# A change to a kernel

A Trainium2 kernel in raw Bass. Each change is traced through the code before it is run; then its result is given, and at the end why.

## The inputs

From the reference program:

~~~python
D_MODEL = 1024
BATCH = 1
SEQ = 512
DEPTH = 2
GRID_W = 64
CTX_LEN = 256
EPS = 1e-6
POOL_WINDOWS = (2, 4, 8, 16)
N_POOL_GROUPS = 4
POOL_GROUP_DIM = D_MODEL // 8
POOL_WIDTH = N_POOL_GROUPS * POOL_GROUP_DIM
N_FOURIER_HEADS = 4
FOURIER_HEAD_DIM = D_MODEL // 8
FOURIER_WIDTH = N_FOURIER_HEADS * FOURIER_HEAD_DIM
PF_WIDTH = POOL_WIDTH + FOURIER_WIDTH
HEAD_DIM = 128
N_Q_HEADS = D_MODEL // HEAD_DIM
N_KV_HEADS = 2
GQA_GROUP = N_Q_HEADS // N_KV_HEADS
Q_WIDTH = N_Q_HEADS * HEAD_DIM
KV_WIDTH = N_KV_HEADS * HEAD_DIM
QKV_WIDTH = Q_WIDTH + 2 * KV_WIDTH
Q_BLOCK = 128
ROPE_THETA = 10000.0
ROPE_PAIRS = HEAD_DIM // 4
D_FF = 2816
CONV_W = 3
N_MOD = 6
N_EVEN = (DEPTH + 1) // 2
N_ODD = DEPTH // 2
kernel_name = 'hybrid_pool_fourier_gqa_dit_prefix'
_drawn_inputs = setup_inputs
def setup_inputs(seed: int = 0) -> dict:
    key = jax.random.key(seed)
    ks = jax.random.split(key, 24)
    f32 = jnp.float32
    nrm = lambda k, shape, s: jax.random.normal(k, shape, f32) * s
    D = D_MODEL
    return {
        'x': nrm(ks[0], (BATCH, SEQ, D), 1.0),
        'c': nrm(ks[1], (BATCH, D), 1.0),
        'ctx': nrm(ks[2], (BATCH, CTX_LEN, D), 1.0),
        'c_ctx': nrm(ks[3], (D,), 1.0),
        'ada_w': nrm(ks[4], (DEPTH, D, N_MOD * D), 0.5 * D ** -0.5),
        'ada_b': nrm(ks[5], (DEPTH, N_MOD * D), 0.01),
        'norm1_g': 1.0 + nrm(ks[6], (DEPTH, D), 0.02),
        'norm2_g': 1.0 + nrm(ks[7], (DEPTH, D), 0.02),
        'pf_w_in': nrm(ks[8], (N_EVEN, D, PF_WIDTH), D ** -0.5),
        'pool_w': nrm(ks[9], (N_EVEN, N_POOL_GROUPS, POOL_GROUP_DIM, POOL_GROUP_DIM), POOL_GROUP_DIM ** -0.5),
        'pool_scale': 1.0 + nrm(ks[10], (N_EVEN, POOL_WIDTH), 0.1),
        'fourier_w': nrm(ks[11], (N_EVEN, N_FOURIER_HEADS, FOURIER_HEAD_DIM, FOURIER_HEAD_DIM), FOURIER_HEAD_DIM ** -0.5),
        'pf_w_out': nrm(ks[12], (N_EVEN, PF_WIDTH, D), PF_WIDTH ** -0.5),
        'attn_w_qkv': nrm(ks[13], (N_ODD, D, QKV_WIDTH), D ** -0.5),
        'q_norm_g': 1.0 + nrm(ks[14], (N_ODD, HEAD_DIM), 0.02),
        'k_norm_g': 1.0 + nrm(ks[15], (N_ODD, HEAD_DIM), 0.02),
        'attn_w_o': nrm(ks[16], (N_ODD, Q_WIDTH, D), Q_WIDTH ** -0.5),
        'ffn_w_up': nrm(ks[17], (DEPTH, D, 2 * D_FF), D ** -0.5),
        'ffn_conv_w': nrm(ks[18], (DEPTH, CONV_W, 2 * D_FF), CONV_W ** -0.5),
        'ffn_conv_b': nrm(ks[19], (DEPTH, 2 * D_FF), 0.01),
        'ffn_w_down': nrm(ks[20], (DEPTH, D_FF, D), D_FF ** -0.5),
        'final_g': 1.0 + nrm(ks[21], (D,), 0.02),
    }
def setup_inputs(seed=0):
    import zlib
    import numpy as np
    out = dict(_drawn_inputs(seed))
    spreads = {}
    factors = {'ctx': 5.46,
     'ada_b': 3.967,
     'norm1_g': 8.0,
     'norm2_g': 6.721,
     'pool_scale': 2.69,
     'q_norm_g': 8.0,
     'k_norm_g': 8.0,
     'ffn_conv_b': 8.0,
     'final_g': 2.737}
    for name, (base, spread) in spreads.items():
        noise = np.random.default_rng([zlib.crc32(name.encode()), seed]).standard_normal(out[name].shape)
        drawn = base * np.exp(spread * noise) if base else spread * noise
        out[name] = __import__('jax').numpy.asarray(drawn.astype(out[name].dtype))
    for name, factor in factors.items():
        out[name] = (out[name] * factor).astype(out[name].dtype)
    return out
~~~

## The kernel

This version passes the check below. Parts that the changes do not touch are left out, as marked.

~~~python
from contextlib import ExitStack
import concourse.bass as bass
import numpy as np
from concourse import mybir
F32 = mybir.dt.float32
F32R = mybir.dt.float32r
BF16 = mybir.dt.bfloat16
ALU = mybir.AluOpType
ACT = mybir.ActivationFunctionType
AX_X = mybir.AxisListType.X
P = 128
D = 1024
KT = D // P
L = 512
C = 256
T = L + C
FF = 2816
FT = FF // P
GROUPS = (8, 8, 6)
NH, NKV, DH = 8, 2, 128
GQA = NH // NKV
GRID_W = 64
EPS = 1e-6
BW = 1024
RAW, RING = 2, 4
LAG = 3
PAD = 8
UL, UC, UW = PAD, PAD + L + 2 * PAD, L + C + 4 * PAD
STREAMS = ((0, 0, L), (1, L, T))
LATENT = STREAMS[:1]
def numbered(names, start=0):
    return {n: start + i for i, n in enumerate(names)}
def plan():
# ... lines 34 to 46 left out
        units += [("q", h)] + ([("ss", 1 + h)] if h else [])
    units += [("ss", 9)]
    n = NH * 4
    for i in range(n + LAG + 1):
        units += [("s", i)] * (i < n) + [("t", i - LAG)] * (LAG <= i < n + LAG)
        if i >= LAG + 4 and (i - LAG) % 4 == 0:
            units += [("pv", (i - LAG) // 4 - 1)]
    units += [("o", m) for m in range(KT)] + ["n3"] + ffn(1) + ["n4"]
    splits = (["ab"] + [("h", 0, k) for k in range(KT)] + [ ("u", 0), ("u", 1), ("va", 0), ("vb", 0), ("u", 2),
              ("va", 1), ("vb", 1), ("u", 3), ("va", 2), ("vb", 2), ("va", 3), ("vb", 3)]
              + [("pool", g) for g in range(4)] + ["dft0", "dft1", "dftc"] + [("y", g) for g in range(4)]
              + [("h", 1, k) for k in range(KT)] + [("g", 0, p) for p in range(FT)]
              + [("h", 2, k) for k in range(KT)] + [("k", 0), "v0", ("k", 1), "v1"] + [("q", h) for h in range(NH)])
    for i in range(LAG, n + LAG + 1):
        splits += [("t", i - LAG)] * (i < n + LAG)
        if i >= LAG + 4 and (i - LAG) % 4 == 0:
            splits += [("pv", (i - LAG) // 4 - 1)]
    splits += [("h", 3, k) for k in range(KT)] + [("g", 1, p) for p in range(FT)]
    return numbered(blocks), numbered(units), numbered(splits), heads
BLK, UNIT, SPLIT, HEADS = plan()
NB = len(BLK)
SHIFT = (0, 24, 48, 72)
GATE = {("mixer", 0): 16, ("ffn", 0): 40, ("mixer", 1): 64, ("ffn", 1): 88}
def kind(unit_name):
    return unit_name if isinstance(unit_name, str) else unit_name[0]
FREED = {n for name, n in UNIT.items() if kind(name) in ("pin", "out", "up", "down", "o")}
ADA_UP, ADA_DOWN = (40, 64, 80), 56
BOTH = 64
def dots_after(t, both=None):
    return 2 * (t + 1) if (t < BOTH if both is None else both) else BOTH + t + 1
def freed_before(n):
    return 1 + sum(m in FREED for m in range(n % 4, n, 4))
V_ADAB, V_N1, V_N2, V_FG = 0, 96, 112, 128
V_PS, V_QG, V_KG, V_EDGE = 136, 140, 141, 142
V_CONV = V_EDGE + 64
NORM_G = (V_N1, V_N2, V_N1 + KT, V_N2 + KT)
NVEC = V_CONV + 4 * 2 * FT
M_MODS = NVEC
M_GAIN = M_MODS + 192
M_ACC = M_GAIN + 64
M_STAT = M_ACC + 8
M_EPS = M_STAT + 16
M_EPSQ = M_EPS + 1
M_QS = M_EPSQ + 1
M_ONES = M_QS + 4 * NH
NSMALL = M_ONES + P
T_COS, T_SIN, T_ID, T_CONV = 0, L, 2 * L, 2 * L + P
NTAB = T_CONV + 4 * 2 * FT
def program(nc, xt, cvec, wstream, adaw, vecs, tabs, out):
    with ExitStack() as ctx:
        def sb(name, shape, dt=F32):
            return ctx.enter_context(nc.sbuf_tensor(name, shape, dt))
        def sem(name):
            return ctx.enter_context(nc.semaphore(name))
# ... lines 101 to 103 left out
        w_hi, w_lo = sb("w_hi", [P, RING, BW], F32R), sb("w_lo", [P, RING, BW], F32R)
        w_raw = sb("w_raw", [P, RAW, BW])
        uv_hi, uv_lo = sb("uv_hi", [P, T + BW], F32R), sb("uv_lo", [P, T + BW], F32R)
        ada_raw = sb("ada_raw", [P, 2 * BW])
        junk = sb("junk", [P, BW], BF16)
        cond = sb("cond", [P, 2 * BW])
        scratch = sb("scratch", [P, 4 * UW])
        small = sb("small", [P, NSMALL])
        psum = ctx.enter_context(nc.psum_tensor("psum", [P, 4, BW], F32))
        x_landed = [sem(f"x_landed{i}") for i in range(4)]
        vecs_landed, cond_landed = sem("vecs_landed"), sem("cond_landed")
        tabs_landed = sem("tabs_landed")
        w_landed = [sem(f"w_landed{i}") for i in range(RAW)]
        ada_landed = [sem(f"ada_landed{i}") for i in range(2)]
        rot_landed = [sem(f"rot_landed{i}") for i in range(2)]
        out_stored = sem("out_stored")
        w_hi_ready, w_lo_ready = sem("w_hi_ready"), sem("w_lo_ready")
        dft_block_used = sem("dft_block_used")
        unit_ready = sem("unit_ready")
        unit_free = [sem(f"unit_free{i}") for i in range(4)]
        hi_ready, lo_ready = sem("hi_ready"), sem("lo_ready")
        cond_ready, dots_ready, mods_ready = sem("cond_ready"), sem("dots_ready"), sem("mods_ready")
        gain_ready, rms_ready, rstd_ready, scaled = sem("gain_ready"), sem("rms_ready"), sem("rstd_ready"), sem("scaled")
        squared, square_used, sumsq_added = sem("squared"), sem("square_used"), sem("sumsq_added")
# ... lines 128 to 134 left out
        def view(buf, at, n):
            return buf[:, at:at + n]
# ... lines 137 to 164 left out
        def slot(n):
            return psum[:, n % 4, :]
        def col(buf, i):
            return buf[:, bass.ds(i, 1)]
        def tile3(buf, i):
            return buf[:, bass.ds(i, 1), :].rearrange("p o n -> p (o n)")
# ... lines 171 to 193 left out
        block = ctx.enter_context(nc.Block())
        @block.sync
        def _(sp):
            sp.wait_ge(cond_landed, 16)
            for b in range(RAW):
                sp.dma_start(w_raw[:, b, :], wstream[b]).then_inc(w_landed[b], 16)
            for q in range(4):
                sp.wait_ge(dots_ready, 2 + 4 * q)
                sp.dma_start(x[:, 2 * q:2 * q + 2, :], xt[:, 2 * q:2 * q + 2, :]).then_inc(x_landed[q], 16)
            with sp.Fori(1, NB // RAW) as i:
                for b in range(RAW):
                    sp.wait_ge(w_lo_ready, i * RAW + (b + 1 - RAW))
                    sp.dma_start(w_raw[:, b, :], wstream[bass.ds(i * RAW + b, 1)].rearrange("o p n -> p (o n)")).then_inc(w_landed[b], 16)
            for b in range(NB // RAW * RAW, NB):
                sp.wait_ge(w_lo_ready, b + 1 - RAW)
                sp.dma_start(w_raw[:, b % RAW, :], wstream[b]).then_inc(w_landed[b % RAW], 16)
        @block.gpsimd
        def _(pool):
            nc.gpsimd.memset(ones, 1.0).then_inc(eps_ready, 1)
            nc.gpsimd.memset(eps, EPS).then_inc(eps_ready, 1)
            nc.gpsimd.memset(eps_q, DH * EPS).then_inc(eps_ready, 1)
            def lo_part(slot_, wait):
                pool.wait_ge(w_hi_ready, wait)
                nc.gpsimd.tensor_tensor(w_lo[:, slot_, :], w_raw[:, slot_ % RAW, :], w_hi[:, slot_, :].bitcast(F32),
                                        ALU.subtract).then_inc(w_lo_ready, 1)
            with pool.Fori(0, NB // RING) as i:
                for j in range(RING):
                    lo_part(j, i * RING + (j + 1))
            for b in range(NB // RING * RING, NB):
                lo_part(b % RING, b + 1)
        @block.scalar
        def _(act):
            act.dma_start(cond[:, :], cvec).then_inc(cond_landed, 16)
            def w_split(b, i=None):
                s, turns = b % RING, 0 if i is None else i * (RING // RAW)
                act.wait_ge(w_landed[s % RAW], (b // RAW + 1) * 16 + (0 if i is None else i * (16 * RING // RAW)))
                nc.scalar.activation(w_hi[:, s, :], w_raw[:, s % RAW, :], ACT.Copy).then_inc(w_hi_ready, 1)
            def w_next(b):
                if b + RING - 1 >= NB:
                    return
                if b >= 1:
                    act.wait_ge(*used_at(b - 1))
                w_split(b + RING - 1)
            def ada_load(t, i=None, waits=True, both=None):
                if waits:
                    n = dots_after(t - 2, both)
                    act.wait_ge(dots_ready, n if i is None else i * (4 * (1 + both)) + n)
                src = adaw[t] if i is None else adaw[bass.ds(i * 4 + t, 1)].rearrange("o p n -> p (o n)")
                act.dma_start(ada_raw[:, (t % 2) * BW:(t % 2 + 1) * BW], src).then_inc(ada_landed[t % 2], 16)
            def unit(name):
                act.wait_ge(unit_ready, UNIT[name] + 1)
            def rms(n, streams):
                unit(f"n{n}")
                if n == 0:
                    act.wait_ge(eps_ready, 3)
                end = streams[-1][2]
                nc.scalar.activation(tile_[3][:, 0:end], slot(UNIT[f"n{n}"])[:, 0:end], ACT.Sqrt,
                                     bias=eps, scale=1.0 / D).then_inc(rms_ready, 1)
            def h_hi_parts(n, streams):
                act.wait_ge(gain_ready, n + 1)
                for k in range(KT):
                    act.wait_ge(scaled, KT * n + k + 1)
                    for s, a, e in streams:
                        ins = nc.scalar.activation(h_hi[:, k, a:e], tile_[k % 2][:, a:e], ACT.Identity,
                                                   bias=mods[:, SHIFT[n] + k, s:s + 1])
                    ins.then_inc(hi_ready, 1)
            ada_load(0, waits=False)
            ada_load(1, waits=False)
            act.dma_start(small[:, 0:NVEC], vecs).then_inc(vecs_landed, 16)
            act.wait_ge(cond_landed, 16)
            for s in range(2):
                nc.scalar.activation(cond[:, s * BW:(s + 1) * BW], cond[:, s * BW:(s + 1) * BW], ACT.Silu).then_inc(cond_ready, 1)
            def x_square(k):
                act.wait_ge(x_landed[k // 2], 16)
                if k >= 2:
                    act.wait_ge(square_used, k - 1)
                nc.scalar.activation(tile_[k % 2], x[:, k, :], ACT.Square).then_inc(squared, 1)
            def ab_hi():
                unit("ab")
                for z in range(2):
                    ins = nc.scalar.activation(ab[0][:, :, z * P:(z + 1) * P],
                                               slot(UNIT["ab"])[:, z * L:(z + 1) * L].rearrange("p (h c) -> p h c", h=4), ACT.Copy)
                ins.then_inc(hi_ready, 1)
            for t in range(2, 18):
                ada_load(t)
                if t < 4:
                    w_split(t - 2)
                if 5 <= t < 13:
                    x_square(t - 5)
                if t == 13:
                    w_split(2)
                    w_next(0)
                if t == 14:
                    rms(0, STREAMS)
                if t == 15:
                    ab_hi()
            h_hi_parts(0, STREAMS)
            def v_hi(kind, h):
                n = UNIT[(kind, h)]
                unit((kind, h))
                t0, nt = (0, 4) if kind == "va" else (4, 2)
                nc.scalar.activation(vv[0][:, t0:t0 + nt, h, :],
                                     slot(n)[:, 0:nt * C].rearrange("p (t c) -> p t c", t=nt), ACT.Copy).then_inc(hi_ready, 1)
            def u_hi(h):
                w_next(BLK[("four", h)])
                unit(("four", h))
                if h >= 1:
                    unit(("vb", h - 1))
                nc.scalar.activation(u_part[0], slot(UNIT[("four", h)])[:, 0:T], ACT.Copy).then_inc(hi_ready, 1)
            def u_copy(g):
                w_next(BLK[("pin", g)])
                unit(("pin", g))
                if g == 0:
                    act.wait_ge(pads_ready, 2)
                if g >= 2:
                    act.wait_ge(lo_ready, SPLIT[("pool", g - 2)] + 1)
                n = UNIT[("pin", g)]
                nc.scalar.activation(upad[g % 2][:, UL:UL + L], slot(n)[:, 0:L], ACT.Copy).then_inc(u_copied, 1)
                nc.scalar.activation(upad[g % 2][:, UC:UC + C], slot(n)[:, L:T], ACT.Copy).then_inc(unit_free[n % 4], 1)
            def pool_hi(g):
                if g == 0:
                    unit(("pin", 3))
                act.wait_ge(pooled, g + 1)
                nc.scalar.activation(h_hi[:, g, 0:L], upad[g % 2][:, UL:UL + L], ACT.Copy)
                nc.scalar.activation(h_hi[:, g, L:T], upad[g % 2][:, UC:UC + C], ACT.Copy).then_inc(hi_ready, 1)
            ada = iter(range(18, 48))
            def ada_loads(n):
                for _ in range(n):
                    t = next(ada, None)
                    if t is not None:
                        ada_load(t)
            u_hi(0); u_copy(0); ada_loads(2); u_hi(1); ada_loads(2)
            v_hi("va", 0); v_hi("vb", 0); u_hi(2); ada_loads(2)
            v_hi("va", 1); v_hi("vb", 1); u_hi(3); ada_loads(2)
            v_hi("va", 2); v_hi("vb", 2); u_copy(1); ada_loads(2)
            v_hi("va", 3); v_hi("vb", 3); ada_loads(2)
            pool_hi(0); u_copy(2)
            pool_hi(1); u_copy(3)
            w_next(BLK["c0"])
# ... lines 333 to 350 left out
            def trunk_squares(n, first_unit, m, i=None):
                nn, end = first_unit + m, T if n <= 2 else L
                turn = lambda step, v: v if i is None else i * step + v
                act.wait_ge(unit_free[nn % 4], turn(1, freed_before(nn) + 1))
                act.wait_ge(sumsq_added, turn(4, (KT + 1) * (n - 1) + 1 + m))
                nc.scalar.activation(tile_[m % 2][:, 0:end], tile3(x, turn(4, m))[:, 0:end], ACT.Square).then_inc(squared, 1)
            def out_phase(first_block, first_unit, n, ada_tiles=None):
                with act.Fori(0, KT // 4) as i:
                    for j in range(4):
                        act.wait_ge(unit_ready, i * 4 + (first_unit + j))
                        w_split(first_block + j + RING - 1, i)
                        if ada_tiles is not None:
                            ada_load(ada_tiles + j, i, both=True)
                        if n is not None:
                            trunk_squares(n, first_unit, j, i)
            ada_loads(2)
            out_phase(BLK[("out", 0)], UNIT[("out", 0)], 1, 32)
            def ffn(l, streams):
                end = streams[-1][2]
# ... lines 370 to 478 left out
            def exps(i):
                act.wait_ge(max_ready, i + 1)
                if i >= 4:
                    unit(("t", i - 4))
                nc.scalar.activation(probs[i % 4], slot(UNIT[("s", i)])[:, 0:T], ACT.Exp, bias=stat[:, i % 4, 0:1],
                                     scale=q_scale[:, i:i + 1], accum_out=stat[:, i % 4, 1:2]).then_inc(exp_ready, 1)
            def t_hi(i):
                unit(("t", i))
                h, qt = i // 4, i % 4
                if qt == 0 and h >= 2:
                    unit(("pv", h - 2))
                nc.scalar.activation(pt[0][:, h % 2, :, qt * P:(qt + 1) * P],
                                     slot(UNIT[("t", i)])[:, 0:T].rearrange("p (k q) -> p k q", k=6), ACT.Copy).then_inc(hi_ready, 1)
            n = NH * 4
            for i in range(n + LAG + 1):
                if 1 <= i <= n:
                    exps(i - 1)
                if LAG <= i < n + LAG:
                    t_hi(i - LAG)
                if i >= LAG + 4 and (i - LAG) % 4 == 0:
                    h = (i - LAG) // 4 - 1
                    unit(("pv", h))
                    nc.scalar.activation(qo[0][:, h, :], slot(UNIT[("pv", h)])[:, 0:L], ACT.Copy).then_inc(hi_ready, 1)
# ... lines 502 to 511 left out
        def _(pe):
            def claim(n, i=None):
                if i is not None:
                    pe.wait_ge(unit_free[n % 4], i + freed_before(n))
                elif n >= 4:
                    pe.wait_ge(*released(n - 4))
            def claim_ahead(n):
                for m in range(n - 4, n):
                    if m not in FREED:
                        pe.wait_ge(*released(m))
            def weights(b, i=None):
                pe.wait_ge(w_lo_ready, b + 1 if i is None else i * RING + (b + 1))
            def mm3(dst, w, a, start, stop):
                nc.tensor.matmul(dst, w[0], a[0], start=start, stop=False)
                nc.tensor.matmul(dst, w[0], a[1], start=False, stop=False)
                return nc.tensor.matmul(dst, w[1], a[0], start=False, stop=stop)
            def wtile(b, k, m=P):
                return [w[:, b % RING, k * m:(k + 1) * m] for w in (w_hi, w_lo)]
            def ones_sum(n, src, spans, start=True, stop=True):
                for a, e in spans:
                    ins = nc.tensor.matmul(slot(n)[:, a:e], ones, src[:, a:e], start=start, stop=stop)
                return ins
            spans = lambda streams: [(a, e) for _, a, e in streams]
            def out_tile(n, b, src, ks, streams, parts=None, i=None, per_k=None):
                claim(n, i)
                weights(b, i)
                for kx, k in enumerate(ks):
                    if per_k is not None:
                        pe.wait_ge(lo_ready, per_k(kx))
                    for a, e in spans(streams):
                        ins = mm3(slot(n)[:, a:e], wtile(b, kx), [s[:, k, a:e] for s in src], kx == 0, kx == len(ks) - 1)
                ins.then_inc(unit_ready, 1)
            def pair_tiles(n, b, src, ks, streams, i=None, per_k=None):
                for kx, k in enumerate(ks):
                    if per_k is not None:
                        pe.wait_ge(lo_ready, per_k(kx))
                    for z in range(2):
                        if kx == 0:
                            claim(n + z, i)
                            weights(b + z, i)
                        for a, e in spans(streams):
                            ins = mm3(slot(n + z)[:, a:e], wtile(b + z, kx), [s[:, k, a:e] for s in src],
                                      kx == 0, kx == len(ks) - 1)
                        if kx == len(ks) - 1:
                            ins.then_inc(unit_ready, 1)
# ... lines 557 to 573 left out
                for kind, tiles in (("va", range(4)), ("vb", range(4, 6))):
# ... lines 575 to 627 left out
            def out_phase(b, n, src, nk, streams, per_k):
                claim_ahead(n)
                with pe.Fori(0, KT // 4) as i:
                    for j in (0, 2):
                        pair_tiles(n + j, b + j, src, range(nk), streams, i, per_k if j == 0 else None)
            def norm_sum(nn, streams):
                n = UNIT[f"n{nn}"]
                claim(n)
                pe.wait_ge(sumsq_added, (KT + 1) * nn)
                for a, e in spans(streams):
                    ins = nc.tensor.matmul(slot(n)[:, a:e], ones, tile_[2][:, a:e], start=True, stop=True)
                ins.then_inc(unit_ready, 1)
            out_phase(BLK[("out", 0)], UNIT[("out", 0)], h_, KT, STREAMS, lambda k: SPLIT[("y", 3)] + 1)
            norm_sum(1, STREAMS)
            def ffn(l, streams):
                for gi, ng in enumerate(GROUPS):
                    b, n = BLK[("up", l, gi, 0)], UNIT[("up", l, gi, 0)]
                    p0 = sum(GROUPS[:gi])
                    per_k = (lambda k: SPLIT[("h", 1 + 2 * l, k)] + 1) if gi == 0 else None
                    claim_ahead(n)
                    with pe.Fori(0, ng // 2) as i:
                        for j in (0, 2):
                            pair_tiles(n + j, b + j, h_, range(KT), streams, i, per_k if j == 0 else None)
                    out_phase(BLK[("down", l, gi, 0)], UNIT[("down", l, gi, 0)], g_, ng, streams,
                              lambda k: SPLIT[("g", l, p0)] + k + 1)
            ffn(0, STREAMS)
# ... lines 654 to 707 left out
                              [p[:, h % 2, k, :] for p in pt], k == 0, k == 5)
                ins.then_inc(unit_ready, 1)
            n = NH * 4
            for i in range(n + LAG + 1):
                if i < n:
                    scores(i)
                if LAG <= i < n + LAG:
                    transposes(i - LAG)
                if i >= LAG + 4 and (i - LAG) % 4 == 0:
                    weighted((i - LAG) // 4 - 1)
            out_phase(BLK[("o", 0)], UNIT[("o", 0)], qo, NH, LATENT, lambda k: SPLIT[("pv", k)] + 1)
            norm_sum(3, LATENT)
# ... lines 720 to 722 left out
        def _(dve):
            V = nc.vector
            def unit(name):
                dve.wait_ge(unit_ready, UNIT[name] + 1)
            for z in range(4):
                V.memset(stat[:, z, :], 0.0).then_inc(unit_free[z], 1)
            def ada_tile(t, j, both, i=None, per=4):
                turns = 0 if i is None else i * (16 * per // 2)
                dve.wait_ge(ada_landed[t % 2], 16 * (t // 2 + 1) + turns)
                w = ada_raw[:, (t % 2) * BW:(t % 2 + 1) * BW]
                if t % 4 == 0 and t:
                    dve.wait_ge(mods_ready, t // 4 if i is None else i * (per // 4) + t // 4)
                for s in range(1 + both):
                    n = dots_after(t, both) - both + s
                    if n <= 2:
                        dve.wait_ge(cond_ready, n)
                    if n > 1:
                        dve.wait_ge(dots_ready, n - 1 if i is None else i * (per * (1 + both)) + (n - 1))
                    V.tensor_tensor_reduce(junk[:, :], w, cond[:, s * BW:(s + 1) * BW], 1.0, 0.0, ALU.mult,
                                           ALU.add, ada_acc[:, j, s:s + 1]).then_inc(dots_ready, 1)
            def ada_add(t0, both, i=None, per=4):
                n = dots_after(t0 + 3, both)
                dve.wait_ge(dots_ready, n if i is None else i * (per * (1 + both)) + n)
                tt = t0 if i is None else i * per + t0
                for s in range(1 + both):
                    ins = V.tensor_tensor(mods[:, bass.ds(tt, 4), s], ada_acc[:, :, s],
                                          small[:, bass.ds(V_ADAB + tt, 4)], ALU.add)
                ins.then_inc(mods_ready, 1)
# ... lines 751 to 756 left out
            def rstd(n, end):
                dve.wait_ge(rms_ready, n + 1)
                V.reciprocal(tile_[3][:, 0:end], tile_[3][:, 0:end]).then_inc(rstd_ready, 1)
            def norm(n, streams):
                end = streams[-1][2]
                rstd(n, end)
                dve.wait_ge(rstd_ready, n + 1)
                dve.wait_ge(gain_ready, n + 1)
                def scale_x(k):
                    if k >= 2:
                        dve.wait_ge(lo_ready, SPLIT[("h", n, k - 2)] + 1)
                    for s, a, e in streams:
                        ins = V.scalar_tensor_tensor(tile_[k % 2][:, a:e], x[:, k, a:e], gains[:, n, k, s:s + 1],
                                                     tile_[3][:, a:e], ALU.mult, ALU.mult)
                    ins.then_inc(scaled, 1)
# ... lines 772 to 782 left out
                for j in range(4):
                    ada_tile(t0 + j, j, True)
                ada_add(t0, True)
            n = UNIT["ab"]
            dve.wait_ge(hi_ready, SPLIT["ab"] + 1)
            for z in range(2):
                ins = V.tensor_tensor(ab[1][:, :, z * P:(z + 1) * P],
# ... lines 790 to 797 left out
            def lo_of(name, dst, src, hi, n=None):
                dve.wait_ge(hi_ready, SPLIT[name] + 1)
                V.tensor_tensor(dst, src, hi.bitcast(F32), ALU.subtract).then_inc(lo_ready, 1)
            ada = iter(range(16, 32))
            def ada_tiles(count):
                for _ in range(count):
                    t = next(ada, None)
                    if t is None:
                        return
                    ada_tile(t, t % 4, True)
                    if t % 4 == 3:
                        ada_add(t - 3, True)
            def u_lo(h):
                n = UNIT[("four", h)]
                lo_of(("u", h), u_part[1], slot(n)[:, 0:T], u_part[0])
            def v_lo(kind, h):
                n = UNIT[(kind, h)]
                t0, nt = (0, 4) if kind == "va" else (4, 2)
                lo_of((kind, h), vv[1][:, t0:t0 + nt, h, :], slot(n)[:, 0:nt * C].rearrange("p (t c) -> p t c", t=nt),
                      vv[0][:, t0:t0 + nt, h, :])
# ... lines 818 to 847 left out
                    ins = V.tensor_tensor(h_lo[:, g, a:a + m], upad[g % 2][:, e0:e0 + m], h_hi[:, g, a:a + m].bitcast(F32),
                                          ALU.subtract)
                ins.then_inc(lo_ready, 1)
            u_lo(0); ada_tiles(2); u_lo(1); ada_tiles(2)
            v_lo("va", 0); v_lo("vb", 0); u_lo(2); ada_tiles(2)
            v_lo("va", 1); v_lo("vb", 1); u_lo(3); ada_tiles(2)
            v_lo("va", 2); v_lo("vb", 2); ada_tiles(2)
            v_lo("va", 3); v_lo("vb", 3); ada_tiles(2)
            for g in range(4):
                pool_group(g)
# ... lines 858 to 864 left out
            for g in range(4):
                n = UNIT[("poolw", g)]
                dve.wait_ge(hi_ready, SPLIT[("y", g)] + 1)
                V.scalar_tensor_tensor(h_lo[:, g, :], slot(n)[:, 0:T], col(small, V_PS + g), h_hi[:, g, :].bitcast(F32),
                                       ALU.mult, ALU.subtract).then_inc(lo_ready, 1)
                ada_tiles(4)
            def add_square(n, m, i=None):
                turn = lambda step, v: v if i is None else i * step + v
                end = T if n <= 2 else L
                dve.wait_ge(squared, turn(4, KT * n + m + 1))
                dve.wait_ge(sumsq_added, turn(4, (KT + 1) * (n - 1) + 1 + m))
                V.tensor_tensor(tile_[2][:, 0:end], tile_[2][:, 0:end], tile_[m % 2][:, 0:end], ALU.add).then_inc(sumsq_added, 1)
            def update(nn, gate, m, streams, i=None):
                turn = lambda step, v: v if i is None else i * step + v
                dve.wait_ge(unit_ready, turn(4, nn + 1))
                xm = tile3(x, turn(4, m))
                for s, a, e in streams:
                    g = mods[:, bass.ds(turn(4, gate + m), 1), s]
                    ins = V.scalar_tensor_tensor(xm[:, a:e], slot(nn)[:, a:e], g, xm[:, a:e], ALU.mult, ALU.add)
                ins.then_inc(unit_free[nn % 4], 1)
            def out_phase(first_unit, gate, streams, n, ada_tiles=None):
                dve.wait_ge(mods_ready, gate // 4 + 2)
                if n is not None:
                    if n == 3:
                        dve.wait_ge(probs_ready, NH * 4)
                        dve.wait_ge(rope_step, 3 * len(HEADS))
                    else:
                        dve.wait_ge(lo_ready, {1: SPLIT[("y", 3)], 2: SPLIT[("g", 0, FT - 1)], 4: SPLIT[("g", 1, FT - 1)]}[n] + 1)
                    V.memset(tile_[2], 0.0).then_inc(sumsq_added, 1)
                with dve.Fori(0, KT // 4) as i:
                    for j in range(4):
                        if ada_tiles is not None:
                            ada_tile(ada_tiles + j, j, True, i)
                            if j == 3:
                                ada_add(ada_tiles, True, i)
                        update(first_unit + j, gate, j, streams, i)
                        if n is not None:
                            add_square(n, j, i)
            def ffn(l, streams):
                ct = conv[l]
                for gi, ng in enumerate(GROUPS):
# ... lines 906 to 997 left out
                dve.wait_ge(inv_ready, i + 1)
                V.tensor_scalar(probs[i % 4], probs[i % 4], r[:, 2:3], None, ALU.mult).then_inc(probs_ready, 1)
            n = NH * 4
            for i in range(n + LAG + 1):
                if i < n:
                    row_max(i)
                if 1 <= i <= n:
# ... lines 1005 to 1007 left out
                    cols = slice(k % 4 * P, (k % 4 + 1) * P)
                    lo_of(("t", k), pt[1][:, k // 4 % 2, :, cols],
                          slot(UNIT[("t", k)])[:, 0:T].rearrange("p (k q) -> p k q", k=6), pt[0][:, k // 4 % 2, :, cols])
                if i >= LAG + 4 and (i - LAG) % 4 == 0:
                    h = (i - LAG) // 4 - 1
                    lo_of(("pv", h), qo[1][:, h, :], slot(UNIT[("pv", h)])[:, 0:L], qo[0][:, h, :])
            out_phase(UNIT[("o", 0)], GATE[("mixer", 1)], LATENT, 3)
# ... lines 1015 to 1041 left out
def by_partition(v):
    return np.asarray(v).reshape(-1, P).T
# ... lines 1044 to 1047 left out
    xt = np.concatenate([feature_tiles(x[0]), feature_tiles(ctx[0])], axis=2)
    cvec = np.ascontiguousarray(np.broadcast_to(np.concatenate([c[0], c_ctx])[None], (P, 2 * D)))
    adaw = np.concatenate([ada_w[l].T.reshape(-1, P, D) for l in range(2)])
# ... lines 1051 to 1088 left out
    vecs = np.concatenate([by_partition(ada_b), by_partition(norm1_g), by_partition(norm2_g), by_partition(final_g),
                           by_partition(pool_scale), by_partition(q_norm_g), by_partition(k_norm_g), edges, convs[0]], axis=1)
# ... lines 1091 to 1094 left out
def kernel(**inputs):
    import concourse.bacc as bacc
    from concourse.bass_utils import run_bass_kernel_spmd
    arrays = {k: np.ascontiguousarray(v) for k, v in lay_out(**{k: np.asarray(v) for k, v in inputs.items()}).items()}
    nc = bacc.Bacc("TRN2", target_bir_lowering=False, num_devices=1)
    args = [nc.dram_tensor(k, a.shape, F32, kind="ExternalInput").ap() for k, a in arrays.items()]
    out = nc.dram_tensor("out", (P, KT, L), F32, kind="ExternalOutput").ap()
    program(nc, *args, out)
# ... lines 1103 to 1105 left out
~~~

## The check

Each version is built for the chip and then run in the instruction-level simulator with its race detector on. The run must end, and the outputs must be finite and agree with the reference within bounds. A version can fail by a data race, a semaphore race, a deadlock, NaN or inf, wrong values, a read of memory that it has not written, or a refusal by the build. The simulator fills memory that was never written with NaN and refuses most reads of bytes that still belong to an earlier tile.

## Change 1, to the kernel above

~~~diff
--- before.py
+++ after.py
@@ -23,6 +23,8 @@
 EPS = 1e-6
 BW = 1024
 RAW, RING = 2, 4
+ADA = 4
+DMA_SCRATCH = 2048
 LAG = 3
 PAD = 8
 UL, UC, UW = PAD, PAD + L + 2 * PAD, L + C + 4 * PAD
@@ -47,9 +49,9 @@
         units += [("q", h)] + ([("ss", 1 + h)] if h else [])
     units += [("ss", 9)]
     n = NH * 4
-    for i in range(n + LAG + 1):
+    for i in range(n + LAG + 2):
         units += [("s", i)] * (i < n) + [("t", i - LAG)] * (LAG <= i < n + LAG)
-        if i >= LAG + 4 and (i - LAG) % 4 == 0:
+        if i >= LAG + 5 and (i - LAG) % 4 == 1:
             units += [("pv", (i - LAG) // 4 - 1)]
     units += [("o", m) for m in range(KT)] + ["n3"] + ffn(1) + ["n4"]
     splits = (["ab"] + [("h", 0, k) for k in range(KT)] + [ ("u", 0), ("u", 1), ("va", 0), ("vb", 0), ("u", 2),
@@ -57,9 +59,9 @@
               + [("pool", g) for g in range(4)] + ["dft0", "dft1", "dftc"] + [("y", g) for g in range(4)]
               + [("h", 1, k) for k in range(KT)] + [("g", 0, p) for p in range(FT)]
               + [("h", 2, k) for k in range(KT)] + [("k", 0), "v0", ("k", 1), "v1"] + [("q", h) for h in range(NH)])
-    for i in range(LAG, n + LAG + 1):
+    for i in range(LAG, n + LAG + 2):
         splits += [("t", i - LAG)] * (i < n + LAG)
-        if i >= LAG + 4 and (i - LAG) % 4 == 0:
+        if i >= LAG + 5 and (i - LAG) % 4 == 1:
             splits += [("pv", (i - LAG) // 4 - 1)]
     splits += [("h", 3, k) for k in range(KT)] + [("g", 1, p) for p in range(FT)]
     return numbered(blocks), numbered(units), numbered(splits), heads
@@ -70,6 +72,7 @@
 def kind(unit_name):
     return unit_name if isinstance(unit_name, str) else unit_name[0]
 FREED = {n for name, n in UNIT.items() if kind(name) in ("pin", "out", "up", "down", "o")}
+ADA_START = 18
 ADA_UP, ADA_DOWN = (40, 64, 80), 56
 BOTH = 64
 def dots_after(t, both=None):
@@ -104,17 +107,17 @@
         w_hi, w_lo = sb("w_hi", [P, RING, BW], F32R), sb("w_lo", [P, RING, BW], F32R)
         w_raw = sb("w_raw", [P, RAW, BW])
         uv_hi, uv_lo = sb("uv_hi", [P, T + BW], F32R), sb("uv_lo", [P, T + BW], F32R)
-        ada_raw = sb("ada_raw", [P, 2 * BW])
+        ada_raw = sb("ada_raw", [P, ADA * BW])
         junk = sb("junk", [P, BW], BF16)
         cond = sb("cond", [P, 2 * BW])
         scratch = sb("scratch", [P, 4 * UW])
         small = sb("small", [P, NSMALL])
         psum = ctx.enter_context(nc.psum_tensor("psum", [P, 4, BW], F32))
         x_landed = [sem(f"x_landed{i}") for i in range(4)]
-        vecs_landed, cond_landed = sem("vecs_landed"), sem("cond_landed")
+        vecs_landed, cond_landed = sem("vecs_landed"), [sem(f"cond_landed{i}") for i in range(2)]
         tabs_landed = sem("tabs_landed")
         w_landed = [sem(f"w_landed{i}") for i in range(RAW)]
-        ada_landed = [sem(f"ada_landed{i}") for i in range(2)]
+        ada_landed = [sem(f"ada_landed{i}") for i in range(ADA)]
         rot_landed = [sem(f"rot_landed{i}") for i in range(2)]
         out_stored = sem("out_stored")
         w_hi_ready, w_lo_ready = sem("w_hi_ready"), sem("w_lo_ready")
@@ -194,12 +197,22 @@
         block = ctx.enter_context(nc.Block())
         @block.sync
         def _(sp):
-            sp.wait_ge(cond_landed, 16)
-            for b in range(RAW):
-                sp.dma_start(w_raw[:, b, :], wstream[b]).then_inc(w_landed[b], 16)
-            for q in range(4):
-                sp.wait_ge(dots_ready, 2 + 4 * q)
-                sp.dma_start(x[:, 2 * q:2 * q + 2, :], xt[:, 2 * q:2 * q + 2, :]).then_inc(x_landed[q], 16)
+            def ada_first(t):
+                sp.dma_start(ada_raw[:, (t % ADA) * BW:(t % ADA + 1) * BW], adaw[t]).then_inc(ada_landed[t % ADA], 16)
+            for t in range(ADA):
+                if t < 2:
+                    sp.dma_start(cond[:, t * BW:(t + 1) * BW], cvec[:, t * BW:(t + 1) * BW]).then_inc(cond_landed[t], 16)
+                ada_first(t)
+            sp.dma_start(small[:, 0:NVEC], vecs).then_inc(vecs_landed, 16)
+            for t in range(ADA, ADA_START):
+                if t < ADA + 4:
+                    q = t - ADA
+                    sp.dma_start(x[:, 2 * q:2 * q + 2, :], xt[:, 2 * q:2 * q + 2, :]).then_inc(x_landed[q], 16)
+                elif t < ADA + 4 + RAW:
+                    b = t - ADA - 4
+                    sp.dma_start(w_raw[:, b, :], wstream[b]).then_inc(w_landed[b], 16)
+                sp.wait_ge(dots_ready, dots_after(t - ADA))
+                ada_first(t)
             with sp.Fori(1, NB // RAW) as i:
                 for b in range(RAW):
                     sp.wait_ge(w_lo_ready, i * RAW + (b + 1 - RAW))
@@ -223,7 +236,6 @@
                 lo_part(b % RING, b + 1)
         @block.scalar
         def _(act):
-            act.dma_start(cond[:, :], cvec).then_inc(cond_landed, 16)
             def w_split(b, i=None):
                 s, turns = b % RING, 0 if i is None else i * (RING // RAW)
                 act.wait_ge(w_landed[s % RAW], (b // RAW + 1) * 16 + (0 if i is None else i * (16 * RING // RAW)))
@@ -236,10 +248,10 @@
                 w_split(b + RING - 1)
             def ada_load(t, i=None, waits=True, both=None):
                 if waits:
-                    n = dots_after(t - 2, both)
+                    n = dots_after(t - ADA, both)
                     act.wait_ge(dots_ready, n if i is None else i * (4 * (1 + both)) + n)
                 src = adaw[t] if i is None else adaw[bass.ds(i * 4 + t, 1)].rearrange("o p n -> p (o n)")
-                act.dma_start(ada_raw[:, (t % 2) * BW:(t % 2 + 1) * BW], src).then_inc(ada_landed[t % 2], 16)
+                act.dma_start(ada_raw[:, (t % ADA) * BW:(t % ADA + 1) * BW], src).then_inc(ada_landed[t % ADA], 16)
             def unit(name):
                 act.wait_ge(unit_ready, UNIT[name] + 1)
             def rms(n, streams):
@@ -257,11 +269,8 @@
                         ins = nc.scalar.activation(h_hi[:, k, a:e], tile_[k % 2][:, a:e], ACT.Identity,
                                                    bias=mods[:, SHIFT[n] + k, s:s + 1])
                     ins.then_inc(hi_ready, 1)
-            ada_load(0, waits=False)
-            ada_load(1, waits=False)
-            act.dma_start(small[:, 0:NVEC], vecs).then_inc(vecs_landed, 16)
-            act.wait_ge(cond_landed, 16)
             for s in range(2):
+                act.wait_ge(cond_landed[s], 16)
                 nc.scalar.activation(cond[:, s * BW:(s + 1) * BW], cond[:, s * BW:(s + 1) * BW], ACT.Silu).then_inc(cond_ready, 1)
             def x_square(k):
                 act.wait_ge(x_landed[k // 2], 16)
@@ -274,19 +283,14 @@
                     ins = nc.scalar.activation(ab[0][:, :, z * P:(z + 1) * P],
                                                slot(UNIT["ab"])[:, z * L:(z + 1) * L].rearrange("p (h c) -> p h c", h=4), ACT.Copy)
                 ins.then_inc(hi_ready, 1)
-            for t in range(2, 18):
-                ada_load(t)
-                if t < 4:
-                    w_split(t - 2)
-                if 5 <= t < 13:
-                    x_square(t - 5)
-                if t == 13:
-                    w_split(2)
-                    w_next(0)
-                if t == 14:
-                    rms(0, STREAMS)
-                if t == 15:
-                    ab_hi()
+            for k in range(KT):
+                x_square(k)
+            w_split(0)
+            w_split(1)
+            rms(0, STREAMS)
+            w_split(2)
+            w_next(0)
+            ab_hi()
             h_hi_parts(0, STREAMS)
             def v_hi(kind, h):
                 n = UNIT[(kind, h)]
@@ -316,17 +320,17 @@
                 act.wait_ge(pooled, g + 1)
                 nc.scalar.activation(h_hi[:, g, 0:L], upad[g % 2][:, UL:UL + L], ACT.Copy)
                 nc.scalar.activation(h_hi[:, g, L:T], upad[g % 2][:, UC:UC + C], ACT.Copy).then_inc(hi_ready, 1)
-            ada = iter(range(18, 48))
+            ada = iter(range(ADA_START, 32))
             def ada_loads(n):
                 for _ in range(n):
                     t = next(ada, None)
                     if t is not None:
                         ada_load(t)
-            u_hi(0); u_copy(0); ada_loads(2); u_hi(1); ada_loads(2)
-            v_hi("va", 0); v_hi("vb", 0); u_hi(2); ada_loads(2)
-            v_hi("va", 1); v_hi("vb", 1); u_hi(3); ada_loads(2)
-            v_hi("va", 2); v_hi("vb", 2); u_copy(1); ada_loads(2)
-            v_hi("va", 3); v_hi("vb", 3); ada_loads(2)
+            u_hi(0); ada_loads(2); u_copy(0); u_hi(1); ada_loads(3)
+            v_hi("va", 0); v_hi("vb", 0); u_hi(2); ada_loads(3)
+            v_hi("va", 1); v_hi("vb", 1); u_hi(3); ada_loads(3)
+            v_hi("va", 2); v_hi("vb", 2); u_copy(1); ada_loads(3)
+            v_hi("va", 3); v_hi("vb", 3)
             pool_hi(0); u_copy(2)
             pool_hi(1); u_copy(3)
             w_next(BLK["c0"])
@@ -352,18 +356,19 @@
                 nn, end = first_unit + m, T if n <= 2 else L
                 turn = lambda step, v: v if i is None else i * step + v
                 act.wait_ge(unit_free[nn % 4], turn(1, freed_before(nn) + 1))
-                act.wait_ge(sumsq_added, turn(4, (KT + 1) * (n - 1) + 1 + m))
+                act.wait_ge(sumsq_added, turn(4, (KT + 1) * (n - 1) + 1 + m - m % 2))
                 nc.scalar.activation(tile_[m % 2][:, 0:end], tile3(x, turn(4, m))[:, 0:end], ACT.Square).then_inc(squared, 1)
             def out_phase(first_block, first_unit, n, ada_tiles=None):
                 with act.Fori(0, KT // 4) as i:
-                    for j in range(4):
-                        act.wait_ge(unit_ready, i * 4 + (first_unit + j))
-                        w_split(first_block + j + RING - 1, i)
-                        if ada_tiles is not None:
-                            ada_load(ada_tiles + j, i, both=True)
+                    for q in (0, 2):
+                        for j in (q, q + 1):
+                            act.wait_ge(unit_ready, i * 4 + (first_unit + j))
+                            w_split(first_block + j + RING - 1, i)
+                            if ada_tiles is not None:
+                                ada_load(ada_tiles + j, i, both=True)
                         if n is not None:
-                            trunk_squares(n, first_unit, j, i)
-            ada_loads(2)
+                            for j in (q, q + 1):
+                                trunk_squares(n, first_unit, j, i)
             out_phase(BLK[("out", 0)], UNIT[("out", 0)], 1, 32)
             def ffn(l, streams):
                 end = streams[-1][2]
@@ -490,12 +495,12 @@
                 nc.scalar.activation(pt[0][:, h % 2, :, qt * P:(qt + 1) * P],
                                      slot(UNIT[("t", i)])[:, 0:T].rearrange("p (k q) -> p k q", k=6), ACT.Copy).then_inc(hi_ready, 1)
             n = NH * 4
-            for i in range(n + LAG + 1):
+            for i in range(n + LAG + 2):
                 if 1 <= i <= n:
                     exps(i - 1)
                 if LAG <= i < n + LAG:
                     t_hi(i - LAG)
-                if i >= LAG + 4 and (i - LAG) % 4 == 0:
+                if i >= LAG + 5 and (i - LAG) % 4 == 1:
                     h = (i - LAG) // 4 - 1
                     unit(("pv", h))
                     nc.scalar.activation(qo[0][:, h, :], slot(UNIT[("pv", h)])[:, 0:L], ACT.Copy).then_inc(hi_ready, 1)
@@ -532,12 +537,10 @@
                     ins = nc.tensor.matmul(slot(n)[:, a:e], ones, src[:, a:e], start=start, stop=stop)
                 return ins
             spans = lambda streams: [(a, e) for _, a, e in streams]
-            def out_tile(n, b, src, ks, streams, parts=None, i=None, per_k=None):
+            def out_tile(n, b, src, ks, streams, i=None):
                 claim(n, i)
                 weights(b, i)
                 for kx, k in enumerate(ks):
-                    if per_k is not None:
-                        pe.wait_ge(lo_ready, per_k(kx))
                     for a, e in spans(streams):
                         ins = mm3(slot(n)[:, a:e], wtile(b, kx), [s[:, k, a:e] for s in src], kx == 0, kx == len(ks) - 1)
                 ins.then_inc(unit_ready, 1)
@@ -628,8 +631,9 @@
             def out_phase(b, n, src, nk, streams, per_k):
                 claim_ahead(n)
                 with pe.Fori(0, KT // 4) as i:
-                    for j in (0, 2):
-                        pair_tiles(n + j, b + j, src, range(nk), streams, i, per_k if j == 0 else None)
+                    pair_tiles(n, b, src, range(nk), streams, i, per_k)
+                    for j in (2, 3):
+                        out_tile(n + j, b + j, src, range(nk), streams, i)
             def norm_sum(nn, streams):
                 n = UNIT[f"n{nn}"]
                 claim(n)
@@ -646,8 +650,9 @@
                     per_k = (lambda k: SPLIT[("h", 1 + 2 * l, k)] + 1) if gi == 0 else None
                     claim_ahead(n)
                     with pe.Fori(0, ng // 2) as i:
-                        for j in (0, 2):
-                            pair_tiles(n + j, b + j, h_, range(KT), streams, i, per_k if j == 0 else None)
+                        pair_tiles(n, b, h_, range(KT), streams, i, per_k)
+                        for j in (2, 3):
+                            out_tile(n + j, b + j, h_, range(KT), streams, i)
                     out_phase(BLK[("down", l, gi, 0)], UNIT[("down", l, gi, 0)], g_, ng, streams,
                               lambda k: SPLIT[("g", l, p0)] + k + 1)
             ffn(0, STREAMS)
@@ -708,12 +713,12 @@
                               [p[:, h % 2, k, :] for p in pt], k == 0, k == 5)
                 ins.then_inc(unit_ready, 1)
             n = NH * 4
-            for i in range(n + LAG + 1):
+            for i in range(n + LAG + 2):
                 if i < n:
                     scores(i)
                 if LAG <= i < n + LAG:
                     transposes(i - LAG)
-                if i >= LAG + 4 and (i - LAG) % 4 == 0:
+                if i >= LAG + 5 and (i - LAG) % 4 == 1:
                     weighted((i - LAG) // 4 - 1)
             out_phase(BLK[("o", 0)], UNIT[("o", 0)], qo, NH, LATENT, lambda k: SPLIT[("pv", k)] + 1)
             norm_sum(3, LATENT)
@@ -727,9 +732,9 @@
             for z in range(4):
                 V.memset(stat[:, z, :], 0.0).then_inc(unit_free[z], 1)
             def ada_tile(t, j, both, i=None, per=4):
-                turns = 0 if i is None else i * (16 * per // 2)
-                dve.wait_ge(ada_landed[t % 2], 16 * (t // 2 + 1) + turns)
-                w = ada_raw[:, (t % 2) * BW:(t % 2 + 1) * BW]
+                turns = 0 if i is None else i * (16 * per // ADA)
+                dve.wait_ge(ada_landed[t % ADA], 16 * (t // ADA + 1) + turns)
+                w = ada_raw[:, (t % ADA) * BW:(t % ADA + 1) * BW]
                 if t % 4 == 0 and t:
                     dve.wait_ge(mods_ready, t // 4 if i is None else i * (per // 4) + t // 4)
                 for s in range(1 + both):
@@ -759,7 +764,8 @@
                 V.reciprocal(tile_[3][:, 0:end], tile_[3][:, 0:end]).then_inc(rstd_ready, 1)
             def norm(n, streams):
                 end = streams[-1][2]
-                rstd(n, end)
+                if n:
+                    rstd(n, end)
                 dve.wait_ge(rstd_ready, n + 1)
                 dve.wait_ge(gain_ready, n + 1)
                 def scale_x(k):
@@ -783,6 +789,8 @@
                 for j in range(4):
                     ada_tile(t0 + j, j, True)
                 ada_add(t0, True)
+                if t0 == 8:
+                    rstd(0, T)
             n = UNIT["ab"]
             dve.wait_ge(hi_ready, SPLIT["ab"] + 1)
             for z in range(2):
@@ -848,10 +856,10 @@
                     ins = V.tensor_tensor(h_lo[:, g, a:a + m], upad[g % 2][:, e0:e0 + m], h_hi[:, g, a:a + m].bitcast(F32),
                                           ALU.subtract)
                 ins.then_inc(lo_ready, 1)
-            u_lo(0); ada_tiles(2); u_lo(1); ada_tiles(2)
-            v_lo("va", 0); v_lo("vb", 0); u_lo(2); ada_tiles(2)
-            v_lo("va", 1); v_lo("vb", 1); u_lo(3); ada_tiles(2)
-            v_lo("va", 2); v_lo("vb", 2); ada_tiles(2)
+            u_lo(0); ada_tiles(2); u_lo(1); ada_tiles(3)
+            v_lo("va", 0); v_lo("vb", 0); u_lo(2); ada_tiles(3)
+            v_lo("va", 1); v_lo("vb", 1); u_lo(3); ada_tiles(3)
+            v_lo("va", 2); v_lo("vb", 2); ada_tiles(3)
             v_lo("va", 3); v_lo("vb", 3); ada_tiles(2)
             for g in range(4):
                 pool_group(g)
@@ -867,7 +875,6 @@
                 dve.wait_ge(hi_ready, SPLIT[("y", g)] + 1)
                 V.scalar_tensor_tensor(h_lo[:, g, :], slot(n)[:, 0:T], col(small, V_PS + g), h_hi[:, g, :].bitcast(F32),
                                        ALU.mult, ALU.subtract).then_inc(lo_ready, 1)
-                ada_tiles(4)
             def add_square(n, m, i=None):
                 turn = lambda step, v: v if i is None else i * step + v
                 end = T if n <= 2 else L
@@ -892,14 +899,17 @@
                         dve.wait_ge(lo_ready, {1: SPLIT[("y", 3)], 2: SPLIT[("g", 0, FT - 1)], 4: SPLIT[("g", 1, FT - 1)]}[n] + 1)
                     V.memset(tile_[2], 0.0).then_inc(sumsq_added, 1)
                 with dve.Fori(0, KT // 4) as i:
-                    for j in range(4):
+                    for q in (0, 2):
                         if ada_tiles is not None:
-                            ada_tile(ada_tiles + j, j, True, i)
-                            if j == 3:
-                                ada_add(ada_tiles, True, i)
-                        update(first_unit + j, gate, j, streams, i)
+                            for j in (q, q + 1):
+                                ada_tile(ada_tiles + j, j, True, i)
+                        for j in (q, q + 1):
+                            update(first_unit + j, gate, j, streams, i)
                         if n is not None:
-                            add_square(n, j, i)
+                            for j in (q, q + 1):
+                                add_square(n, j, i)
+                    if ada_tiles is not None:
+                        ada_add(ada_tiles, True, i)
             def ffn(l, streams):
                 ct = conv[l]
                 for gi, ng in enumerate(GROUPS):
@@ -998,7 +1008,7 @@
                 dve.wait_ge(inv_ready, i + 1)
                 V.tensor_scalar(probs[i % 4], probs[i % 4], r[:, 2:3], None, ALU.mult).then_inc(probs_ready, 1)
             n = NH * 4
-            for i in range(n + LAG + 1):
+            for i in range(n + LAG + 2):
                 if i < n:
                     row_max(i)
                 if 1 <= i <= n:
@@ -1008,7 +1018,7 @@
                     cols = slice(k % 4 * P, (k % 4 + 1) * P)
                     lo_of(("t", k), pt[1][:, k // 4 % 2, :, cols],
                           slot(UNIT[("t", k)])[:, 0:T].rearrange("p (k q) -> p k q", k=6), pt[0][:, k // 4 % 2, :, cols])
-                if i >= LAG + 4 and (i - LAG) % 4 == 0:
+                if i >= LAG + 5 and (i - LAG) % 4 == 1:
                     h = (i - LAG) // 4 - 1
                     lo_of(("pv", h), qo[1][:, h, :], slot(UNIT[("pv", h)])[:, 0:L], qo[0][:, h, :])
             out_phase(UNIT[("o", 0)], GATE[("mixer", 1)], LATENT, 3)
@@ -1096,7 +1106,7 @@
     import concourse.bacc as bacc
     from concourse.bass_utils import run_bass_kernel_spmd
     arrays = {k: np.ascontiguousarray(v) for k, v in lay_out(**{k: np.asarray(v) for k, v in inputs.items()}).items()}
-    nc = bacc.Bacc("TRN2", target_bir_lowering=False, num_devices=1)
+    nc = bacc.Bacc("TRN2", target_bir_lowering=False, num_devices=1, dynamic_dma_scratch_size=DMA_SCRATCH)
     args = [nc.dram_tensor(k, a.shape, F32, kind="ExternalInput").ap() for k, a in arrays.items()]
     out = nc.dram_tensor("out", (P, KT, L), F32, kind="ExternalOutput").ap()
     program(nc, *args, out)
~~~

### Trace

1. Hunks in order.
   - Constants: `ADA = 4`, `DMA_SCRATCH = 2048`, `ADA_START = 18`.
   - `plan`: "pv" moves one turn later in units and splits.
   - `ada_raw`: 2 to 4 slots, 4 `ada_landed` semaphores, two `cond_landed`.
   - SP: issues cond halves, ada 0..17, vecs, x, first two weight blocks.
   - ACT head: 8 squares, `w_split(0)`, `w_split(1)`, `rms(0)`, `w_split(2)`, `w_next(0)`, `ab_hi`; ada loads run 18..31.
   - `trunk_squares`: wait loosened by `m % 2`; ACT and DVE `out_phase` work in pairs.
   - PE: `out_tile` loses `parts` and `per_k`; units 2 and 3 of each turn run singly.
   - DVE: `ada_tile` counts by ADA; `rstd(0, T)` moves after tile group 8; `ada_tiles(4)` in the y loop goes.
   - `Bacc` gets `dynamic_dma_scratch_size`.

2. Ada ring, head. SP writes slot t%4 for t=4 after `dots_ready >= dots_after(0)` = 2, so tile 0's two dots are done; t=17 waits `dots_after(13)` = 28. DVE tile 4 waits `ada_landed[0] >= 32`, tile 15 waits `ada_landed[3] >= 64`. Each slot holds one DMA in flight, since the next is issued only after the dots that waited for the former. That also respects the DMA page of the Trainium skill, where only a full 16 per DMA means landed and two in flight on one semaphore can mislead a wait.

3. Handover from SP to ACT. Tile 18 (slot 2) is loaded by ACT after `dots_after(14)` = 30; tile 14 was SP's. Could the two queues' increments mix? Reaching 30 dots implies tile 14 had landed, so they cannot.

4. Head cycle. Does `rstd(0, T)` between tile groups stall DVE for ever? It waits `rms_ready >= 1`. ACT reaches `rms(0)` after x squares and blocks 0 and 1. x quarters are issued at t=4..7, behind waits of 2, 4, 6 dots; block 0 at t=8 behind 8 dots; block 1 at t=9 behind 10. DVE has made 24 dots before `rstd`; tile 11 needs SP's wait of 16 only. So all is issued. `w_split(2)` waits `w_landed[0] >= 32`, from SP's Fori, which follows the wait of 28 dots, i.e. tile 13, after `rstd`. ACT places `w_split(2)` after `rms(0)`, so the loop is open.

5. The remaining suspicion: `w_split(0)` now follows all squares, and `x_square(k)` waits `square_used`. If PE did "ab" before the n0 sums, it would hang. PE's head lines are left out. The former ACT order took `unit("n0")` before `unit("ab")`, which fits n0 first; the printed lines show no conflict.

6. `norm(0)` skips `rstd` but still waits `rstd_ready >= 1`, which the moved call increments. The count for n=1 stays 2. `tile_[3]` is written by `rms`, then by reciprocal, then read; no printed line writes it between.

7. Ada loads in the mixer. ACT: 2+3+3+3+3 = 14, tiles 18..31. DVE: 2+3+3+3+3+2 = 16, tiles 16..31. Run by hand: ACT 20,21,22 wait tiles 16,17,18; DVE does 16,17 after `u_lo(0)` and 18,19,20 after `u_lo(1)`, whose `u_hi(1)` precedes those loads. ACT 23,24,25 wait tiles 19,20,21; tile 21 follows `u_lo(2)`, and `u_hi(2)` is earlier on ACT. ACT 26..28 wait 22..24; tile 24 follows `u_lo(3)`, and `u_hi(3)` is earlier on ACT. ACT 29..31 wait 25..27; tile 27 follows `v_lo("vb", 2)`, whose `v_hi` is earlier. No cycle. `mods_ready` reaches 8 here; the mixer-0 out phase asks `16 // 4 + 2` = 6.

8. Loop counts. `turns = i * (16 * 4 // 4)` = 16 per trip, one tile per slot per trip: right. ACT, t=32, trip 0: `dots_after(28, True)` = 58; trip 1 adds 8, 66 = tile 32 done. At the switch to one dot, t=64 waits `64 + 60 + 1` = 125 where 122 would do; t=67 waits 128, exactly tile 63. All are at most 128, so satisfiable, and none is short. Callers inside `ffn` are left out.

9. Out phase, pairs. Trip 0: ACT j=0 waits units before the first, splits block +3, loads 32; j=1 waits unit 0, splits +4, loads 33; then squares 0 and 1. DVE: tiles 32, 33, updates 0, 1, adds 0, 1. PE units 0 and 1 need only blocks 0 and 1, so unit 0 does not hang on DVE. Tile 34 is loaded after ACT's squares 1, which wait update 1, earlier on DVE. Trip 1: unit 4 claims the slot freed by update 0; unit 5 needs block 5, split at j=2 after unit 1. It goes on.

10. The loosened wait. m=1 waits `sumsq_added >= 9(n-1)+1`, the memset. Is `tile_[1]` still being read? Its last sum reader is the former pair's. m=3 waits 9(n-1)+3, adds 0 and 1 done; add 1 is the reader of `tile_[1]`. Trip 1, m=1: +4, add 3 done. For the first m=1, `unit_free` of unit 1 also places it after the memset and its waits. Closed for both parities. `add_square` keeps its own chain on `tile_[2]`.

11. `ada_add` now ends each trip; tile 36 waits `mods_ready` 8+1, so `ada_acc` is not overwritten early. The first trip's wait is 8.

12. PE single tiles. `out_tile` claims and waits for its own block with `i`; units stay in order, and first-trip `per_k` waits in the pair cover every k before units 2 and 3. Left-out callers passing `per_k` cannot be seen; no printed caller does.

13. "pv" shift. First i=8 gives h=0, a middle i=20 gives h=3, last i=36 gives h=7, inside range 37; five places agree. `t_hi` of head h waits pv h-2, now three turns earlier: satisfied. Slots: after a pv at turn j, t(j-2) takes s(j)'s slot; `exps(j)` stands before `t_hi(j-2)` on ACT and needs only `row_max(j)` and t(j-4). s(j+1) takes t(j-4)'s slot, whose `lo_of` is earlier. At the end pv 7 still follows t 31.

14. Space: `ada_raw` grows by 8 KiB a partition, and the scratch, 16 KiB by the SBUF page of the Trainium skill, shrinks to 2 KiB. Printed GpSimd code issues no DMA, so its rings stay unused there. The full total cannot be formed. The Trainium skill does not say whether a scratch of 2048 is taken.

15. Weighing: no printed line fails. The riskiest new access is ACT's write of `tile_[m % 2]` under the loosened wait; `1 + m - m % 2` closes it, as each parity's reader is in the former pair. Residual risk is the unseen PE head order and `ffn`. The forecast is a pass.

Verdict before the run: it passes the check (chance of passing: 80 in 100).

### Result

The version passed the check.

## Why change 1 passed

A near version deadlocked:

~~~text
DeadlockException: Deadlock detected!
simulate(): machine quiescent with 6 timeline(s) still parked — deadlock:
  Core 0: ACT waits for DVE, DVE waits for ACT.
  The program has branches, so an instruction said to be still to come may never run.
  Core 0: ACT is stuck at I-394 (RegisterAlu, just before kernel.py:360): unit_free1 (Sem122) is 3 and must be >= 4. DVE I-7149 (TensorScalarPtr, kernel.py:888) would add 1, but comes 11 instructions after I-7114, where DVE is stuck; 13 more instructions would add to it.
[cut]
~~~

From that version to this one:

~~~diff
--- before.py
+++ after.py
@@ -361,11 +361,13 @@
             def out_phase(first_block, first_unit, n, ada_tiles=None):
                 with act.Fori(0, KT // 4) as i:
-                    for j in range(4):
-                        act.wait_ge(unit_ready, i * 4 + (first_unit + j))
-                        w_split(first_block + j + RING - 1, i)
-                        if ada_tiles is not None:
-                            ada_load(ada_tiles + j, i, both=True)
+                    for q in (0, 2):
+                        for j in (q, q + 1):
+                            act.wait_ge(unit_ready, i * 4 + (first_unit + j))
+                            w_split(first_block + j + RING - 1, i)
+                            if ada_tiles is not None:
+                                ada_load(ada_tiles + j, i, both=True)
                         if n is not None:
-                            trunk_squares(n, first_unit, j, i)
+                            for j in (q, q + 1):
+                                trunk_squares(n, first_unit, j, i)
             out_phase(BLK[("out", 0)], UNIT[("out", 0)], 1, 32)
             def ffn(l, streams):
~~~

The easiest place to break is the loop `out_phase(BLK[("out", 0)], UNIT[("out", 0)], 1, 32)`, where ACT loads modulation tiles and also squares x. By the code, DVE now runs both `ada_tile` calls of a pair before either `update`. So tile 33 must have landed before update 0 can release unit 0. ACT must therefore issue load 33 before it waits for that release.

The new ACT loop does so: `for q in (0, 2):` issues both `ada_load` calls of a pair, and only then calls `trunk_squares`, whose first line waits `unit_free[nn % 4]`. Load 34 follows the squares of units 0 and 1, which need only updates 0 and 1, and these stand before tile 34 on DVE.

The near version kept `for j in range(4)`, with the square straight after each load. ACT then waited for update 0 before issuing load 33, while DVE waited for tile 33 before update 0. Its message shows the ACT half: `unit_free1 (Sem122) is 3 and must be >= 4`, and the instruction that would add 1 is a DVE TensorScalarPtr that comes 11 instructions after the point where DVE is stuck. DVE's own wait is cut off; it is likely the `ada_landed` wait of the pair's second tile. The message does not name the trip or the unit.

The trace in hindsight. The forecast was right. Step 9 decided it: it put load 33 before the squares of units 0 and 1, and load 34 after update 1, which is the ordering that the near version lacks. Step 15 ranked the loosened `sumsq_added` wait as riskiest instead; the near run shows that the pair order was the fragile point. Step 5 (PE's head order), the `ffn` callers in step 8 and the left-out callers in step 12 rested on left-out lines, and step 14 left the SBUF total and the scratch size open. The pass settles these for the build and the simulator; a chip run is not run.

To carry over. When one engine's loop is regrouped into pairs, check that the engine feeding it issues every load of a pair before it waits for a release that the first engine gives only after consuming the whole pair.
